# A change to a kernel

A Trainium2 kernel in raw Bass. Each change is traced through the code before it is run; then its result is given, and at the end why.

## The inputs

From the reference program:

~~~python
D_MODEL = 1024
BATCH = 1
SEQ = 256
DEPTH = 2
N_HEADS = 16
HEAD_DIM = D_MODEL // N_HEADS
N_KV_GROUPS = 4
HEADS_PER_GROUP = N_HEADS // N_KV_GROUPS
N_BRANCH = 3
CMP_LEN = 32
CMP_STRIDE = 16
CMP_HIDDEN = 4 * HEAD_DIM
SLC_LEN = 64
SLC_TOP_N = 16
WINDOW = 512
Q_BLOCK = 64
D_FF = 2816
CONV_WIDTH = 3
RMS_EPS = 1e-6
NEG_INF = -1e30
FORCE_SCORE = 1e30
GRID_W = 64
CTX_LEN = 256
N_MIXERS = 3
Q_BLOCK_2 = 128
ROPE_BASE = 10000.0
NORM_EPS = 1e-6
DIFF_DH = 64
DIFF_HEADS = D_MODEL // (2 * DIFF_DH)
GQA_DH = 128
GQA_HEADS = D_MODEL // GQA_DH
GQA_KV_HEADS = max(GQA_HEADS // 4, 1)
GQA_GROUP = GQA_HEADS // GQA_KV_HEADS
GLA_HEADS = 4
GLA_DK = D_MODEL // 2
GLA_DV = D_MODEL
GLA_DK_H = GLA_DK // GLA_HEADS
GLA_DV_H = GLA_DV // GLA_HEADS
GLA_GATE_RANK = 16
GLA_TAU = 16.0
GLA_CHUNK = 64
FFN_HIDDEN = ((8 * D_MODEL // 3 + 255) // 256) * 256
N_A = len(range(0, DEPTH, N_MIXERS))
N_B = len(range(1, DEPTH, N_MIXERS))
N_C = len(range(2, DEPTH, N_MIXERS))
def setup_inputs(seed=0):
    out = dict(first_inputs(seed))
    for name, value in second_inputs(seed + 1).items():
        if name != "x":
            out[name + "_2"] = value
    return out
def setup_inputs(seed=0):
    import zlib
    import numpy as np
    out = dict(_drawn_inputs(seed))
    spreads = {}
    factors = {'ada_b': 2.814,
     'kv_norm_g': 3.07,
     'kv_ada_b': 8.0,
     'cmp_pos': 3.199,
     'ada_b_2': 5.0,
     'norm1_g_2': 8.0,
     'norm2_g_2': 8.0,
     'diff_q_norm_2': 8.0,
     'diff_k_norm_2': 8.0,
     'diff_lambda_q1_2': 64.0,
     'diff_lambda_k1_2': 64.0,
     'diff_lambda_q2_2': 8.0,
     'diff_lambda_k2_2': 8.0,
     'diff_subln_2': 8.0,
     'gqa_q_norm_2': 8.0,
     'gqa_k_norm_2': 8.0}
    for name, (base, spread) in spreads.items():
        noise = np.random.default_rng([zlib.crc32(name.encode()), seed]).standard_normal(out[name].shape)
        drawn = base * np.exp(spread * noise) if base else spread * noise
        out[name] = jnp.asarray(drawn.astype(out[name].dtype))
    for name, factor in factors.items():
        out[name] = (out[name] * factor).astype(out[name].dtype)
    return out
~~~

## The kernel

This version passes the check below. Parts that the changes do not touch are left out, as marked.

~~~python
from contextlib import ExitStack, contextmanager
import concourse.bass as bass
import numpy as np
from concourse import mybir
F32 = mybir.dt.float32
F32R = mybir.dt.float32r
ALU = mybir.AluOpType
ACT = mybir.ActivationFunctionType
AX_X = mybir.AxisListType.X
P = 128
D = 1024
KC = D // P
SEQ = 256
FF = 2816
FC = FF // P
UNIT = 2048
WCOL = UNIT // KC
RING = 3
ADA_RING = 2
EPS = 1e-6
DH = 64
HEADS = 16
GROUPS = 4
R = HEADS // GROUPS
CMP_LEN, CMP_STRIDE = 32, 16
N_CMP = (SEQ - CMP_LEN) // CMP_STRIDE + 1
NB = GROUPS * N_CMP
# ... lines 28 to 36 left out
class Tally:
    def __init__(self, marks=None):
        self.known = marks
        self.marks = {}
        self.now = {}
    def done(self, ins, sem, label=None, by=1):
        ins.then_inc(sem, by)
        self.now[sem.name] = self.now.get(sem.name, 0) + by
        if label is not None:
            assert label not in self.marks, label
            self.marks[label] = self.now[sem.name]
    def at(self, label):
        return 1 if self.known is None else self.known[label]
def trace(nc, t, io, out, stop):
    ctx = ExitStack()
    with ctx:
        def sb(name, shape, dt=F32):
# ... lines 54 to 63 left out
        mid = sb("mid", [P, FC * 512])
        silu_t = sb("silu_t", [P, 2, 512])
        gate_b = sb("gate_b", [P, 2, D])
        diag = sb("diag", [P, 2, 512])
        ident = sb("ident", [P, P])
# ... lines 69 to 79 left out
        bank_all = ctx.enter_context(nc.psum_tensor("bank", [P, 8, 512], F32))
        bank = [bank_all[:, i, :] for i in range(8)]
# ... lines 82 to 93 left out
        ada_col = sem("ada_col")
# ... lines 95 to 105 left out
        pe_s = sem("pe_s")
        dve_s = sem("dve_s")
        act_s = sem("act_s")
        pool_s = sem("pool_s")
# ... lines 110 to 134 left out
        def rv(v):
            return v if v < CMP_AT else v + 1
# ... lines 137 to 172 left out
        def add(kind, w_in, w_out, T, nvec, v0, g_pre, g_post, weight, steps, parts, bsteps, Td=None):
# ... lines 174 to 188 left out
        half, one = 0.5, 1.0
# ... lines 190 to 225 left out
        def has_vec(s, i):
            return s["dv"] or s["nvec"] == 3 or s["nvec"] == 1 and i is None
        def pause_bank(nxt):
# ... lines 229 to 243 stand in the diff
            return nsa_slot["t", i, (nsa_jobs[i][3] + P - 1) // P - 1]
        def slope(g, r):
            return 2.0 ** (-8.0 * (g * R + r + 1) / HEADS)
# ... lines 247 to 249 left out
        ada_first = [ada[:, 0, :], ada[:, 1, :], flat_gate, stage[:, 2, :], mid[:, 0:UNIT], mid[:, 2 * UNIT:3 * UNIT], mid[:, 3 * UNIT:4 * UNIT],
# ... lines 251 to 254 left out
        class Wide:
            def __init__(w, s):
                w.diff = s["kind"] == "diff"
                w.dh = 64 if w.diff else 128
                w.hh = WCOL // w.dh
                w.rope = io["rope64"] if w.diff else io["rope128"]
                w.norms = ("diff_q_norm_2", "diff_k_norm_2") if w.diff else ("gqa_q_norm_2", "gqa_k_norm_2")
# ... lines 262 to 288 left out
        def d_max(J, m_=slice(0, 2)):
# ... lines 290 to 341 left out
        def h_at(buf, s, k, tt, n=1):
# ... lines 343 to 363 left out
        at = [KEEP]
# ... lines 365 to 369 left out
        kT = keep(2, GROUPS, 256).rearrange("p (b g t) -> p b g t", b=2, g=GROUPS)
        vn = keep(2, 2, 256).rearrange("p (b k c) -> p b k c", b=2, k=2)
        kcT = keep(NB)
        vc = keep(GROUPS * DH)
        dist = keep(2, 256).rearrange("p (t s) -> p t s", t=2)
        dist_c = keep(2, N_CMP).rearrange("p (t s) -> p t s", t=2)
        seen_c = keep(2, N_CMP).rearrange("p (t s) -> p t s", t=2)
        kc2 = mid[:, 0:2 * GROUPS * 272].rearrange("p (k g t) -> p k g t", k=2, g=GROUPS)
        blk = mid[:, 2176:2176 + 2 * 16 * NB].rearrange("p (k c n) -> p k c n", k=2, c=16)
        hx, hx2, hx3, hg = (flat_diag[:, k * 256:(k + 1) * 256] for k in range(4))
        gT = hx2.rearrange("p (h n) -> p h n", h=2)
        def blk_in(kv, c):
            o = 2176 + (kv * 16 + c) * NB
            return mid[:, o:o + 64]
# ... lines 384 to 389 left out
        def cmp_weight(q, kv, c):
            dst, cs, _ = [x for x in cmp_places(q, kv) if x[1].start <= c < x[1].stop][0]
            return dst[:, (c - cs.start) * 256:(c - cs.start + 1) * 256]
        qT = mid[:, 2048:4096].rearrange("p (c t) -> p c t", c=KC)
# ... lines 394 to 404 stand in the diff
        iota_t = mid[:, 10240:10496].bitcast(mybir.dt.int32)
        block = ctx.enter_context(nc.Block())
        @block.sync
        def _(sp):
# ... lines 409 to 414 left out
            def load_vec(v, src, j, half, i=None):
                for q in (2 * half, 2 * half + 1):
                    n = rv(v) * VEC_UNITS + q
# ... lines 418 to 443 left out
            def load_cmp(prev, s):
# ... lines 445 to 448 left out
                sp.wait_ge(ada_sum, rv(prev["v"] + prev["nvec"] - 1) + 1)
# ... lines 450 to 480 left out
            for s in subs:
# ... lines 482 to 504 left out
                elif s["kind"] == "conv":
# ... lines 506 to 508 left out
                    for n in range(12):
                        load_unit(u, col_unit(s["w_in"], (1, 2, 0)[n % 3] * D + n // 3 * WCOL), KC)
                        u += 1
                        if n in halves:
                            vi, half = halves[n]
# ... lines 514 to 536 left out
        def _(pool):
# ... lines 538 to 553 left out
            for tt in range(2):
# ... lines 555 to 564 left out
                t.done(g.tensor_copy(dist_c[:, tt, :], iota_t[:, 0:N_CMP]), pool_s, ("distc0", tt))
                pool.wait_ge(pool_s, t.at(("distc0", tt)))
                for buf, fill in ((dist_c, MASKED), (seen_c, 0.0)):
                    last = g.affine_select(out=buf[:, tt, :], in_=buf[:, tt, :], compare_op=ALU.is_ge, fill=fill,
                                           base=-first_end, pattern=[[-CMP_STRIDE, N_CMP]], channel_multiplier=1)
# ... lines 570 to 576 left out
            def lo_pair(s, k, c):
                tag = f"s{s['n']}"
                pool.wait_ge(act_s, t.at((tag, "hi", k, c)))
                hi = h_at(h_hi, s, k, 2 * c, 2).bitcast(F32).rearrange("p (t c) -> p t c", t=2)
# ... lines 581 to 594 stand in the diff
                        for k0, n in groups(s, tt):
                            if not lo_second(s, k0, tt):
                                lo(s, k0, n, tt)
# ... lines 598 to 601 left out
                if s["kind"] == "nsa":
                    nsa_pool(f"s{s['n']}")
        @block.scalar
        def _(act):
            a = nc.scalar
            def split(n, i=None, per=0):
# ... lines 608 to 614 left out
                a.copy(w_hi[:, s, :], stage[:, s, :]).then_inc(hi_done, 1)
            def mid_split(s, j, i=None, first=False):
                T = s["Td"]
                o = s["slots"]
                slot = j % RING
                c = 2 * j * T if i is None else i * (2 * RING * T) + 2 * j * T
                k = 0 if i is None else i * RING
                u = s["u"] + s["units"] + j
                if s["T"] == 512 and j == 0 and i is None:
                    act.wait_ge(w_used, u)
                elif j >= RING or i is not None:
                    act.wait_ge(w_used, u - RING + 1 + k)
# ... lines 627 to 633 stand in the diff
                    act.wait_ge(act_s, t.at((f"s{s['n']}", "o")))
                elif i is None:
                    act.wait_ge(mid_done, s["c"] + (2 * j + 2 if j < RING else 2 * s["bsteps"]))
                a.copy(h_hi[:, o + slot * 2 * T:o + (slot + 1) * 2 * T], mid[:, bass.ds(c, 2 * T)]).then_inc(mhi_done, 1)
            def y_stats(s, tt):
# ... lines 639 to 649 left out
                t.done(a.activation(st(0, tt, 3), st(0, tt, 1), ACT.Sqrt, scale=1.0 / D, bias=st(0, tt, 2)), act_s, (tag, "root", tt))
# ... lines 651 to 673 left out
            def affine(s, k):
                tag = f"s{s['n']}"
                act.wait_ge(pe_s, t.at((tag, "tr", 0, k // 4)))
                t.done(a.activation(h32(s, k, 0), xt(s, 0, k), ACT.Identity, scale=modc[:, s["A"], k:k + 1],
                                    bias=modv[:, mv(s, 0), k:k + 1]), act_s, (tag, "h32", k, 0))
# ... lines 679 to 739 left out
            def table(func):
# ... lines 741 to 744 left out
                else:
                    act.wait_ge(pool_s, t.at("ident"))
# ... lines 747 to 769 left out
            def cmp_act(j):
# ... lines 771 to 773 left out
                elif j == 1:
                    act.wait_ge(pe_s, t.at("cmp_turned"))
                    t.done(a.copy(gT, bank[5][:, 0:256].rearrange("p (h n) -> p h n", h=2)), act_s, "cmp_gT")
                else:
                    act.wait_ge(pe_s, t.at("cmp_out"))
                    a.mul(kcT[0:64, :], bank[6][0:64, 0:NB], 0.5)
                    a.mul(kcT[64:128, :], bank[7][64:128, 0:NB], 0.5)
                    t.done(a.mul(vc[0:N_CMP, :], bank[4][0:N_CMP, 0:GROUPS * DH], 0.5), act_s, "cmp_kept")
            def nsa_act(s, tag):
                u = s["u"]
                act.wait_ge(dve_s, t.at("q_scale"))
                for n in range(4):
                    split(u + n + AHEAD)
                    for q in range(2):
                        act.wait_ge(*unit_part(s, tag, n, q))
                        t.done(a.activation(qT[:, 2 * n + q, :], bank[2 * (n % 2) + q][:, 0:256], ACT.Copy,
                                            scale=q_scale[:, 2 * n + q:2 * n + q + 1]), act_s, (tag, "ev", n, q))
                split(u + 4 + AHEAD)
# ... lines 792 to 801 stand in the diff
                        else:
                            for r in range(R):
# ... lines 804 to 820 stand in the diff
                if w.diff:
                    act.wait_ge(dve_s, t.at((tag, "lsum")))
                    t.done(a.activation(stat[:, 28:30], stat[:, 28:30], ACT.Exp), act_s, (tag, "lexp"))
                for n in range(s["units"] + 1):
                    if n < s["units"]:
                        split(u + n + AHEAD)
                        nt = w.tiles(n)
                        halves = (1, 0) if w.diff and n == 0 else range(nt // 2)
                        for half in halves:
                            act.wait_ge(*unit_part(s, tag, n, half == halves[-1]))
                            b = w.out_bank(n, half)[:, :]
                            if n < w.nk:
                                if 2 <= n:
                                    act.wait_ge(pe_s, t.at((tag, "ut", n - 2)))
                                dst = w.nat(n)[:, half * 512:(half + 1) * 512]
                            else:
                                c0 = (n - w.nk) * WCOL
                                dst = w.v[:, 2 * half:2 * half + 2, c0:c0 + WCOL]
# ... lines 839 to 849 left out
                    if 0 <= i < w.nk:
                        act.wait_ge(pe_s, t.at((tag, "ut", i)))
                        for c in range(2):
                            k = w.tiles(i) * P
                            if w.diff and i == 0 and c == 0:
                                act.wait_ge(*ring_free(rv(s["v"] - 1) * VEC_UNITS + 3))
# ... lines 856 to 861 left out
            def diff_act(s, tag, w):
                jobs = diff_jobs
                for J in range(len(jobs) + 4):
# ... lines 865 to 869 left out
                    if J < len(jobs):
# ... lines 871 to 875 left out
                        for m_ in range(2):
                            ins = a.activation(probs_d[(J + 2) % 4][m_][:, 0:nk], bank[2 * b + m_][:, 0:nk], ACT.Exp,
                                               bias=d_max(J, slice(m_, m_ + 1)), accum_out=d_den(J, m_))
# ... lines 879 to 883 left out
                    if 0 <= J - 4 and jobs[J - 4][1] == 3:
                        h = jobs[J - 4][0]
                        act.wait_ge(pe_s, t.at((tag, "pv", J - 4)))
# ... lines 887 to 900 left out
            def gqa_act(s, tag, w):
                jobs = gqa_jobs
                for J in range(len(jobs) + 3):
# ... lines 904 to 914 left out
                    if 0 <= J - 3 and jobs[J - 3][1] == 1:
                        h = jobs[J - 3][0]
                        act.wait_ge(pe_s, t.at((tag, "pv", J - 3)))
# ... lines 918 to 998 left out
        def _(dve):
# ... lines 1000 to 1006 left out
            def mid_split(s, j, i=None):
                T = s["Td"]
                o = s["slots"]
                slot = j % RING
                c = 2 * j * T if i is None else i * (2 * RING * T) + 2 * j * T
                r = slice(o + slot * 2 * T, o + (slot + 1) * 2 * T)
                dve.wait_ge(mhi_done, s["b"] + j + 1 + (0 if i is None else i * RING))
                v.tensor_tensor(h_lo[:, r], mid[:, bass.ds(c, 2 * T)], h_hi[:, r].bitcast(F32), ALU.subtract).then_inc(mlo_done, 1)
            def vec_row(vi, i=None, z=4):
                dve.wait_ge(ada_used, ring_free(rv(vi) * VEC_UNITS + 3)[1] + (0 if i is None else i * VEC_UNITS))
                v.tensor_copy(ada_row[:, :], bank[z][:, :]).then_inc(ada_rowed, 1)
            def vec_col(vi, i=None, z=5, o=0):
                dve.wait_ge(ada_sum, rv(vi) + 1 + (0 if i is None else i))
                src = bank[z][:, o:o + 16].rearrange("p (c s h) -> p s h c", c=4, s=2)
                for st in range(2):
                    if i is None:
                        dst, b = modv[:, vi, 8 * st:8 * st + 8], cols[:, bias_col(vi):bias_col(vi) + 8]
                    else:
                        flat = modv[:, :, :].rearrange("p v c -> p (v c)")
                        dst = flat[:, bass.ds(i * 16 + (vi * 16 + 8 * st), 8)]
                        b = cols[:, bass.ds(i * 8 + bias_col(vi), 8)]
                    ins = v.tensor_tensor(dst.rearrange("p (h c) -> p h c", h=2), src[:, st], b.rearrange("p (h c) -> p h c", h=2), ALU.add)
                ins.then_inc(ada_col, 1)
            def acc_ops(vi, ks, i=None):
                b = 0 if VECS[vi] < 20 else 1
                for kk in ks:
# ... lines 1033 to 1037 left out
                    if kk == 0:
                        dve.wait_ge(ada_sum, rv(vi) + (0 if i is None else i))
# ... lines 1040 to 1047 left out
            def acc_col(vi, z, i=None):
                dve.wait_ge(ada_sum, rv(vi) + (1 if i is None else i))
# ... lines 1050 to 1058 left out
                ins.then_inc(ada_col, 1)
            def mod_in(s, tag):
                dve.wait_ge(ada_col, max(rv(mv(s, 0)), rv(mv(s, 1))) + 1)
# ... lines 1062 to 1184 left out
            def gate(s, tag, st):
                if st == 0:
                    dve.wait_ge(ada_col, rv(mv(s, 2)) + 1)
# ... lines 1188 to 1223 left out
            def cmp_gelu():
# ... lines 1225 to 1229 left out
                t.done(v.tensor_scalar(hx3, hx2, 0.044715, 1.0, ALU.mult, ALU.add), dve_s, "cmp_poly")
                dve.wait_ge(dve_s, t.at("cmp_poly"))
                t.done(v.tensor_tensor(hx3, hx3, hx, ALU.mult), dve_s, "cmp_gin")
            def cmp_gelu_end():
                dve.wait_ge(act_s, t.at("cmp_tanh"))
                v.scalar_tensor_tensor(out=hg, in0=hx2, scalar=1.0, in1=hx, op0=ALU.add, op1=ALU.mult).then_inc(ada_col, 1)
            def nsa_dve(s, tag):
# ... lines 1237 to 1241 left out
                t.done(v.tensor_scalar(gsig[:, :, :], gsig[:, :, :], 1.0, None, ALU.add), dve_s, (tag, "g1"))
                dve.wait_ge(dve_s, t.at((tag, "g1")))
                t.done(v.reciprocal(gsig[:, :, :], gsig[:, :, :]), dve_s, (tag, "gsig"))
                for tt in range(2):
                    dve.wait_ge(dve_s, t.at((tag, "gsig")))
# ... lines 1247 to 1295 stand in the diff
                        t.done(v.reciprocal(n_stat(i, 3), n_stat(i, 2)), dve_s, (tag, "inv", i))
# ... lines 1297 to 1311 stand in the diff
                        dve.wait_ge(pe_s, t.at((tag, "slot", n)))
# ... lines 1313 to 1318 stand in the diff
                q4 = dh // 4
                dve.wait_ge(tables_landed, 64 if w.diff or subs[0]["kind"] == "gqa" else 128)
                if w.diff:
# ... lines 1322 to 1324 left out
                    t.done(v.reduce_sum(stat[:, 28:30], lam_in[:, 0:4:2, :], AX_X), dve_s, (tag, "lsum"))
                    dve.wait_ge(act_s, t.at((tag, "lexp")))
                    t.done(v.scalar_tensor_tensor(out=NEG_LAM, in0=stat[:, 29:30], scalar=-LAMBDA_INIT, in1=stat[:, 28:29],
                                                  op0=ALU.add, op1=ALU.subtract), dve_s, (tag, "lam"))
# ... lines 1329 to 1384 left out
            def diff_dve(s, tag, w):
# ... lines 1386 to 1389 left out
                for J in range(len(jobs) + 1):
# ... lines 1391 to 1399 left out
                    if 0 <= J - 1:
# ... lines 1401 to 1403 left out
                        dve.wait_ge(act_s, t.at((tag, "exp", i)))
                        t.done(v.reciprocal(d_inv(i), d_den(i, 1)), dve_s, (tag, "inv", i))
                        dve.wait_ge(dve_s, t.at((tag, "inv", i)))
                        t.done(v.scalar_tensor_tensor(out=d_coef(i), in0=d_inv(i), scalar=NEG_LAM, in1=d_den(i, 0), op0=ALU.mult, op1=ALU.mult), dve_s, (tag, "coef", i))
                        dve.wait_ge(dve_s, t.at((tag, "coef", i)))
# ... lines 1409 to 1425 left out
            def gqa_dve(s, tag, w):
                jobs = gqa_jobs
                for J in range(len(jobs) + 1):
# ... lines 1429 to 1434 left out
                    if 0 <= J - 1:
                        i = J - 1
                        b = i % 2
                        dve.wait_ge(act_s, t.at((tag, "exp", i)))
# ... lines 1439 to 1454 left out
            for si, s in enumerate(subs):
# ... lines 1456 to 1465 left out
                if s["kind"] == "ffn":
                    def step(j, i=None):
# ... lines 1468 to 1471 left out
                        for q in range(2):
                            k = 0 if i is None else i * 6
                            dve.wait_ge(silu_done, s["sc"] + 2 * j + q + 1 + k)
# ... lines 1475 to 1479 left out
                            v.tensor_tensor(mid[:, bass.ds(o, T)], silu_t[:, q, 0:T], bank[2 + q][:, 0:T], ALU.mult).then_inc(mid_done, 1)
# ... lines 1481 to 1507 left out
                elif s["kind"] == "conv":
                    w0 = col_at["a_conv"]
                    for j in range(4):
# ... lines 1511 to 1517 left out
                        for q in range(2):
# ... lines 1519 to 1537 left out
                            t.done(v.scalar_tensor_tensor(out=y2, in0=vp[:, 1:257], scalar=w(1), in1=y1, op0=ALU.mult, op1=ALU.add), dve_s, L("y1"))
                            dve.wait_ge(dve_s, t.at(L("y1")))
                            t.done(v.scalar_tensor_tensor(out=y1, in0=vp[:, 2:258], scalar=w(2), in1=y2, op0=ALU.mult, op1=ALU.add), dve_s, L("y2"))
# ... lines 1541 to 1545 left out
                            v.tensor_tensor(mid[:, k * T:(k + 1) * T], y1, bank[6 + q][:, 0:256], ALU.mult).then_inc(mid_done, 1)
# ... lines 1547 to 1551 left out
                elif s["kind"] == "kv":
                    kv_dve(s, tag)
                    continue
                elif s["kind"] == "nsa":
# ... lines 1556 to 1562 stand in the diff
                        mid_split(s, j + 1, i)
                    if i is not None or j + AHEAD < s["bsteps"]:
                        split(s["u"] + s["units"] + j + AHEAD, i, RING)
                    if j == 0 and i is None and s["kind"] in ("nsa", "gqa"):
# ... lines 1567 to 1569 left out
                    if s["kind"] == "conv" and j < 2:
# ... lines 1571 to 1583 left out
        def _(pe):
# ... lines 1585 to 1603 left out
            def vec_sum(vi, i=None, z=5, o=0):
                k = 0 if i is None else i
                if vi or i is not None:
                    pe.wait_ge(ada_col, rv(vi) + k)
                pe.wait_ge(ada_rowed, rowed(rv(vi)) + k)
                for c in range(4):
                    ins = m.matmul(bank[z][:, o + 4 * c:o + 4 * c + 4], ada_row[:, c * P:(c + 1) * P], sel[:, :], start=True, stop=True)
                ins.then_inc(ada_sum, 1)
            def acc_sum(vi, z, i=None):
                pe.wait_ge(acc_s, acc_base(vi) + (8 if i is None else i * 8))
                pe.wait_ge(ada_col, rv(vi) + (0 if i is None else i - 1))
# ... lines 1615 to 1678 left out
            def down(s, tag, after, after_s):
# ... lines 1680 to 1684 left out
                pe.wait_ge(ada_col, rv(s["v"] + (0 if s["kind"] == "conv" else 2 if s["dv"] else s["nvec"] - 1)) + 1)
# ... lines 1686 to 1693 left out
                def products(j, i, tt, kcs=(0, 1), halves=((0, 1),)):
                    slot, ms = (u + j) % RING, j % RING
                    for hs in halves:
                        for kc in kcs:
# ... lines 1698 to 1701 left out
                            for n, (a_, w_) in enumerate(passes):
                                for h in hs:
                                    ins = m.matmul(y_bank(T, tt, h)[:, :], a_[:, r:r + P],
                                                   w_[:, slot, kc * D + h * 512:kc * D + (h + 1) * 512],
# ... lines 1706 to 1709 left out
                def step(j, i):
                    ready(j, i)
                    for tt in range(n_tiles):
                        if s["kind"] == "diff" and j == 0 and tt == 2:
# ... lines 1714 to 1719 stand in the diff
                step(1, None)
                if s["kind"] in ("nsa", "gqa"):
                    gate(s, tag, 0)
# ... lines 1723 to 1776 left out
            def kv_pe(s, tag):
                u, T = s["u"], s["T"]
                for n in range(6):
                    pe.wait_ge(lo_done, u + n + 1)
                    if n == 1:
                        pe.wait_ge(ada_col, rv(subs[s["n"] - 1]["v"] + 4) + 1)
# ... lines 1783 to 1799 left out
            def cmp_first(tag):
# ... lines 1801 to 1804 left out
                pe.wait_ge(pool_s, t.at(lo_mark(subs[4], KC - 1)))
# ... lines 1806 to 1813 left out
            def cmp_turn():
                pe.wait_ge(ada_col, CMP_AT + 1)
# ... lines 1816 to 1830 left out
            def nsa_pe(s, tag):
# ... lines 1832 to 1846 left out
                ins.then_inc(w_used, 1)
                pe.wait_ge(act_s, t.at((tag, "ev", 3, 1)))
                pe.wait_ge(act_s, t.at((tag, "gexp")))
# ... lines 1850 to 1910 stand in the diff
                    if n < s["units"]:
                        pe.wait_ge(lo_done, u + n + 1)
                        nt = w.tiles(n)
                        order = (2, 3, 0, 1) if w.diff and n == 0 else range(nt)
                        if n == 1 and not w.diff:
                            pe.wait_ge(dve_s, t.at(lo_mark(s, s["ks"][-1], s["cs"][1])))
                        for tt in order:
                            half = tt // 2
                            if n >= 2 and tt % 2 == 0 and half < w.tiles(n - 2) // 2:
                                pe.wait_ge(act_s, t.at((tag, "ev", n - 2, half)))
                            ins = rows_product(s, tag, w.out_bank(n, half)[:, tt % 2 * WCOL:(tt % 2 + 1) * WCOL],
# ... lines 1922 to 1926 left out
                            if w.diff and n == 0 and tt == 2:
# ... lines 1928 to 1944 left out
                for J in range(len(jobs) + lag + 1):
                    if J < len(jobs):
                        h, tt, k0 = jobs[J]
                        b = J % 2
                        if J >= 2:
                            pe.wait_ge(act_s, t.at((tag, "exp", J - 2)))
# ... lines 1951 to 1968 left out
                    if w.diff and J == len(jobs) + 2:
                        pe.wait_ge(act_s, t.at((tag, "exp", len(jobs) - 1)))
# ... lines 1971 to 2001 left out
            pe.wait_ge(pool_s, t.at("ident"))
# ... lines 2003 to 2017 left out
            for si, s in enumerate(subs):
                tag = f"s{si}"
                u, c, T = s["u"], s["c"], s["T"]
                def up_step(j, i, parts, banks, first, also=None):
                    k = 0 if i is None else i * 3
                    for part in range(parts):
                        n = u + parts * j + part
                        pe.wait_ge(lo_done, n + 1 + k * parts)
                        for q in range(2):
                            if s["kind"] == "ffn":
                                if part == 0 and (s["sc"] + 2 * j + q >= 2 or i is not None):
                                    pe.wait_ge(silu_done, s["sc"] + 2 * j + q - 1 + 2 * k)
# ... lines 2030 to 2068 left out
                elif s["kind"] == "conv":
                    v0 = s["v"]
                    def early_gate():
                        pe.wait_ge(ada_col, rv(v0) + 1)
# ... lines 2073 to 2105 left out
def rope(dh):
    token = np.arange(SEQ)
    half = dh // 2
# ... lines 2109 to 2116 left out
def kernel(**inputs):
# ... lines 2118 to 2123 left out
    marks = program(bacc.Bacc("TRN2", target_bir_lowering=False, num_devices=1), shapes, None)
# ... lines 2125 to 2128 left out
~~~

## The check

Each version is built for the chip and then run in the instruction-level simulator with its race detector on. The run must end, and the outputs must be finite and agree with the reference within bounds. A version can fail by a data race, a semaphore race, a deadlock, NaN or inf, wrong values, a read of memory that it has not written, or a refusal by the build. The simulator fills memory that was never written with NaN and refuses most reads of bytes that still belong to an earlier tile.

## Change 1, to the kernel above

~~~diff
--- before.py
+++ after.py
@@ -229,15 +229,19 @@
             return 5 if nxt["xb"] == 0 else 2
         def unit_part(s, tag, n, q):
             return (w_used, s["u"] + n + 1) if q else (pe_s, t.at((tag, "pu", n)))
-        nsa_jobs = [(g, tt, br, N_CMP if br == 0 else (tt + 1) * P) for g in range(GROUPS) for tt in range(2) for br in (1, 2, 0)]
+        nsa_jobs = [(g, tt, br, N_CMP if br == 0 else (tt + 1) * P) for g in range(GROUPS)
+                    for tt, br in ((0, 1), (0, 2), (0, 0), (1, 0), (1, 1), (1, 2))]
+        nsa_first = {6 * g + 4 * tt: 2 * g + tt for g in range(GROUPS) for tt in range(2)}
+        nsa_opens = {6 * g + 3 * tt: 2 * g + tt for g in range(GROUPS) for tt in range(2)}
+        nsa_closes = {6 * g + 2 + 3 * tt: 2 * g + tt for g in range(GROUPS) for tt in range(2)}
+        nsa_vec = {2 + 2 * n: (n // 2, n % 2) for n in range(12)}
         nsa_slots = []
-        for J in range(len(nsa_jobs) + 7):
-            if 0 <= J - 2 < len(nsa_jobs):
-                nsa_slots += [("t", J - 2, kt) for kt in range((nsa_jobs[J - 2][3] + P - 1) // P)]
-            if J >= 6 and (J - 6) % 3 == 2:
-                nsa_slots.append(("f", (J - 6) // 3, 0))
+        for J in range(len(nsa_jobs) + 3):
+            if 0 <= J - 3 < len(nsa_jobs):
+                nsa_slots += [("t", J - 3, kt) for kt in range((nsa_jobs[J - 3][3] + P - 1) // P)]
+            if J - 1 in nsa_vec and nsa_vec[J - 1][1]:
+                nsa_slots.append(("v", nsa_vec[J - 1][0], 0))
         nsa_slot = {x: n for n, x in enumerate(nsa_slots)}
-        nsa_vec = {2 + 2 * n: (n // 2, n % 2) for n in range(12)}
         def after_kv(s):
             return s["n"] > 0 and subs[s["n"] - 1]["kind"] == "kv"
         def last_slot(i):
@@ -394,11 +398,20 @@
         probs = [a.rearrange("p (r s) -> p r s", r=R) for a in
                  (gate_b[:, 0, :], gate_b[:, 1, :], diag[:, :, :].rearrange("p h d -> p (h d)"),
                   silu_t[:, :, :].rearrange("p h d -> p (h d)"))]
-        o_sum = [mid[:, o:o + 256] for o in (5120, 5376)]
-        o_add = [mid[:, o:o + 256] for o in (9700, 9956)]
         def n_stat(J, f):
             o = J % 8 * 32 + f * 4
             return w2[:, :, :].rearrange("p k d -> p (k d)")[:, o:o + R]
+        def nsa_probs(J):
+            g, tt, br, _ = nsa_jobs[J]
+            if br == 0:
+                return mid[:, 5120 + 64 * tt:5184 + 64 * tt].rearrange("p (r s) -> p r s", r=R)
+            return probs[2 * tt + br - 1]
+        def nsa_score(J, r):
+            g, tt, br, nk = nsa_jobs[J]
+            o = 256 + 16 * tt if br == 0 else (br - 1) * nk
+            return bank[r][:, o:o + nk]
+        def o_bank(K):
+            return bank[6][64 * (K % 2):64 * (K % 2) + 64, :]
         pT = [mid[:, o:o + 1024].rearrange("p (k n) -> p k n", k=2) for o in (10240, 4096)]
         assert at[0] <= 9700
         conv_t = mid[:, 9700:9700 + 2 * 258].rearrange("p (q t) -> p q t", q=2)
@@ -581,14 +594,11 @@
                 dst = h_at(h_lo, s, k, 2 * c, 2).rearrange("p (t c) -> p t c", t=2)
                 t.done(g.tensor_tensor(dst, h32_pair(k), hi, ALU.subtract), pool_s, (tag, "lo", k, c))
             def nsa_pool(tag):
-                for i, (g_, tt, br, nk) in enumerate(nsa_jobs):
-                    if br == 1:
-                        continue
-                    k, c = i // 3, i // 3 * 2 + i % 3 - 1
-                    pool.wait_ge(dve_s, t.at((tag, "omul", i)))
-                    if br == 0:
-                        pool.wait_ge(pool_s, t.at((tag, "add", c - 1)))
-                    t.done(g.tensor_tensor(o_sum[k % 2], o_sum[k % 2], o_add[c % 2], ALU.add), pool_s, (tag, "add", c))
+                for J, (g_, tt, br, nk) in enumerate(nsa_jobs):
+                    pool.wait_ge(dve_s, t.at((tag, "coef", J)))
+                    pr = nsa_probs(J)[:, :, 0:nk]
+                    cf = n_stat(J, 4).unsqueeze(2).broadcast_to([P, R, nk])
+                    t.done(g.tensor_tensor(pr, pr, cf, ALU.mult), pool_s, (tag, "scaled", J))
             for s in subs:
                 if s["T"] == 256:
                     for tt in range(2):
@@ -627,7 +637,7 @@
                 if s["kind"] == "diff" and j == 0:
                     act.wait_ge(act_s, t.at((f"s{s['n']}", "evo", 1)))
                 elif s["kind"] == "nsa":
-                    act.wait_ge(dve_s, t.at((f"s{s['n']}", "evac", nsa_slot["f", 2 * j + 1, 0])))
+                    act.wait_ge(act_s, t.at((f"s{s['n']}", "o", 2 * j + 1)))
                 elif s["kind"] == "gqa" and j == 0:
                     act.wait_ge(act_s, t.at((f"s{s['n']}", "evO", 1)))
                 elif s["kind"] not in ("ffn", "conv"):
@@ -792,10 +802,10 @@
                 act.wait_ge(w_used, u + 5)
                 t.done(a.activation(gsig[:, :, :], bank[0][:, 0:96].rearrange("p (t c) -> p t c", t=2), ACT.Exp, scale=-1.0), act_s, (tag, "gexp"))
                 jobs = nsa_jobs
-                for J in range(len(jobs) + 3):
+                for J in range(len(jobs) + 5):
                     if J < len(jobs):
                         g, tt, br, nk = jobs[J]
-                        pr = probs[J % 4]
+                        pr = nsa_probs(J)
                         act.wait_ge(dve_s, t.at((tag, "bias", J)))
                         if br == 0:
                             ins = a.activation(pr[:, :, 0:nk], pr[:, :, 0:nk], ACT.Exp, scale=-1.0)
@@ -804,17 +814,23 @@
                                 ins = a.activation(pr[:, r, 0:nk], pr[:, r, 0:nk], ACT.Exp, scale=-1.0,
                                                    bias=n_stat(J, 0)[:, r:r + 1], accum_out=n_stat(J, 1)[:, r:r + 1])
                         t.done(ins, act_s, (tag, "exp", J))
-                    if 0 <= J - 2 < len(jobs):
-                        i = J - 2
-                        g, tt, br, nk = jobs[i]
+                    if 0 <= J - 3 < len(jobs):
+                        i = J - 3
+                        w = min(P, jobs[i][3])
+                        n = nsa_slot["t", i, 0]
                         if i >= 2:
                             act.wait_ge(pe_s, t.at((tag, "pv", i - 2)))
-                        for kt in range(1):
-                            n = nsa_slot["t", i, kt]
-                            w = min(P, nk - kt * P)
-                            act.wait_ge(pe_s, t.at((tag, "slot", n)))
-                            t.done(a.copy(pT[i % 2][0:w, kt, :], bank[4 + n % 2][0:w, :]), act_s, (tag, "evac", n))
-                    if J == len(jobs) + 2:
+                        act.wait_ge(pe_s, t.at((tag, "slot", n)))
+                        t.done(a.copy(pT[i % 2][0:w, 0, :], bank[4 + n % 2][0:w, :]), act_s, (tag, "evac", n))
+                    if J - 5 in nsa_closes:
+                        K = nsa_closes[J - 5]
+                        g, tt = K // 2, K % 2
+                        act.wait_ge(pe_s, t.at((tag, "pv", J - 5)))
+                        for e in range(2):
+                            o = mid[64 * e:64 * e + 64, 0:2048].rearrange("p (c t) -> p c t", c=KC)[:, 2 * g:2 * g + 2, tt * P:(tt + 1) * P]
+                            ins = a.copy(o, o_bank(K).rearrange("p (c e q) -> p e c q", c=2, e=2)[:, e])
+                        t.done(ins, act_s, (tag, "o", K))
+                    if J == 12:
                         mid_split(s, 0)
             def wide_act(s, tag):
                 w, u = Wide(s), s["u"]
@@ -1247,49 +1263,34 @@
                     ins = v.tensor_scalar(gsig[:, tt, 0:HEADS], gsig[:, tt, 0:HEADS], seen_c[:, tt, 0:1], None, ALU.mult)
                 t.done(ins, dve_s, (tag, "gates"))
                 jobs = nsa_jobs
-                for J in range(len(jobs) + 8):
-                    if 0 <= J - 4 < len(jobs):
-                        i = J - 4
-                        g, tt, br, nk = jobs[i]
-                        k, c = i // 3, i // 3 * 2 + i % 3 - 1
-                        dve.wait_ge(pe_s, t.at((tag, "pv", i)))
-                        if J - 2 in nsa_vec and nsa_vec[J - 2][1]:
-                            vec_col(s["v"] + nsa_vec[J - 2][0], z=6, o=256)
-                        if br == 1:
-                            dst = o_sum[k % 2]
-                            if k >= 2:
-                                dve.wait_ge(pe_s, t.at((tag, "slot", nsa_slot["f", k - 2, 0])))
-                        else:
-                            dst = o_add[c % 2]
-                            if c >= 2:
-                                dve.wait_ge(pool_s, t.at((tag, "add", c - 2)))
-                        cf = n_stat(i, 4).unsqueeze(2).broadcast_to([P, R, DH])
-                        dve.wait_ge(dve_s, t.at((tag, "coef", i)))
-                        t.done(v.tensor_tensor(dst.rearrange("p (r d) -> p r d", r=R),
-                                               bank[6][:, 0:256].rearrange("p (r d) -> p r d", r=R), cf, ALU.mult), dve_s, (tag, "omul", i))
+                for J in range(len(jobs) + 3):
+                    if J - 2 in nsa_vec and nsa_vec[J - 2][1]:
+                        vi = nsa_vec[J - 2][0]
+                        vec_col(s["v"] + vi, z=4 + nsa_slot["v", vi, 0] % 2)
                     if J < len(jobs):
                         g, tt, br, nk = jobs[J]
-                        pr = probs[J % 4]
+                        pr = nsa_probs(J)
                         d = dist_c[:, tt, :] if br == 0 else dist[:, tt, 0:nk]
-                        dve.wait_ge(pe_s, t.at((tag, "s", J)))
-                        if J >= 4:
-                            dve.wait_ge(pe_s, t.at((tag, "slot", last_slot(J - 4))))
+                        if J >= 6:
+                            dve.wait_ge(pe_s, t.at((tag, "slot", last_slot(J - 6))))
                         for r in range(R):
-                            sc = bank[2 * (J % 2) + r % 2][:, r // 2 * 256:r // 2 * 256 + nk]
-                            ins = v.tensor_tensor_reduce(out=pr[:, r, 0:nk], in0=sc, in1=d, scale=-slope(g, r), scalar=3.0e38,
+                            dve.wait_ge(pe_s, t.at((tag, "s", 2 * g + (tt if br else 0), r)))
+                            ins = v.tensor_tensor_reduce(out=pr[:, r, 0:nk], in0=nsa_score(J, r), in1=d, scale=-slope(g, r), scalar=3.0e38,
                                                          op0=ALU.add, op1=ALU.min, accum_out=n_stat(J, 0)[:, r:r + 1])
-                        t.done(ins, dve_s, (tag, "least", J) if br == 0 else (tag, "bias", J))
+                            t.done(ins, dve_s, (tag, "least", J, r))
                         if br == 0:
-                            dve.wait_ge(dve_s, t.at((tag, "least", J)))
+                            dve.wait_ge(dve_s, t.at((tag, "least", J, R - 1)))
                             least = n_stat(J, 0).unsqueeze(2).broadcast_to([P, R, nk])
                             t.done(v.tensor_tensor(pr[:, :, 0:nk], pr[:, :, 0:nk], least, ALU.subtract), dve_s, (tag, "bias", J))
+                        else:
+                            t.marks[(tag, "bias", J)] = t.at((tag, "least", J, R - 1))
                     if 0 <= J - 1 < len(jobs):
                         i = J - 1
                         g, tt, br, nk = jobs[i]
                         dve.wait_ge(act_s, t.at((tag, "exp", i)))
                         den = n_stat(i, 1)
                         if br == 0:
-                            t.done(v.reduce_sum(den, probs[i % 4][:, :, 0:nk], AX_X), dve_s, (tag, "den", i))
+                            t.done(v.reduce_sum(den, nsa_probs(i)[:, :, 0:nk], AX_X), dve_s, (tag, "den", i))
                             dve.wait_ge(dve_s, t.at((tag, "den", i)))
                         t.done(v.tensor_scalar(n_stat(i, 2), den, 1e-30, None, ALU.max), dve_s, (tag, "dmax", i))
                         dve.wait_ge(dve_s, t.at((tag, "dmax", i)))
@@ -1297,15 +1298,8 @@
                         dve.wait_ge(dve_s, t.at((tag, "inv", i)))
                         gate_ = gsig[:, tt, br * HEADS + g * R:br * HEADS + (g + 1) * R]
                         t.done(v.tensor_tensor(n_stat(i, 4), n_stat(i, 3), gate_, ALU.mult), dve_s, (tag, "coef", i))
-                    if J >= 7 and (J - 7) % 3 == 2:
-                        k = (J - 7) // 3
-                        g, tt, _, _ = jobs[3 * k]
-                        n = nsa_slot["f", k, 0]
-                        dve.wait_ge(pe_s, t.at((tag, "slot", n)))
-                        o = mid[:, 0:2048].rearrange("p (c t) -> p c t", c=KC)[:, 2 * g:2 * g + 2, tt * P:(tt + 1) * P]
-                        t.done(v.tensor_copy(o, bank[4 + n % 2][:, 0:256].rearrange("p (c t) -> p c t", c=2)), dve_s, (tag, "evac", n))
-                    if 0 <= J - 2 < len(jobs) and jobs[J - 2][3] > P:
-                        i = J - 2
+                    if 0 <= J - 3 < len(jobs) and jobs[J - 3][3] > P:
+                        i = J - 3
                         n = nsa_slot["t", i, 1]
                         if i >= 2:
                             dve.wait_ge(pe_s, t.at((tag, "pv", i - 2)))
@@ -1313,6 +1307,8 @@
                         t.done(v.tensor_copy(pT[i % 2][:, 1, :], bank[4 + n % 2][:, :]), dve_s, (tag, "evac", n))
                     if J in nsa_vec and nsa_vec[J][1]:
                         vec_row(s["v"] + nsa_vec[J][0], z=7)
+                    if J == 14:
+                        mid_split(s, 0)
             def wide_dve(s, tag):
                 w, u = Wide(s), s["u"]
                 dh, hh = w.dh, w.hh
@@ -1556,7 +1552,7 @@
                     nsa_dve(s, tag)
                 elif s["kind"] in ("diff", "gqa"):
                     wide_dve(s, tag)
-                if s["kind"] not in ("ffn", "conv") or T == 512:
+                if s["kind"] in ("diff", "gqa") or T == 512:
                     mid_split(s, 0)
                 def turn_over(j, i):
                     if i is not None or j + 1 < s["bsteps"]:
@@ -1714,6 +1710,8 @@
                             pe.wait_ge(act_s, t.at((tag, "o")))
                         if s["kind"] == "conv" and j == 0 and tt == 1:
                             pe.wait_ge(mid_done, s["c"] + 8)
+                        if s["kind"] == "nsa" and j == 0 and tt == 1:
+                            pe.wait_ge(act_s, t.at((tag, "o", 2 * GROUPS - 1)))
                         ins = products(j, i, tt)
                     ins.then_inc(w_used, 1)
                 step(0, None)
@@ -1850,61 +1848,62 @@
                 jobs = nsa_jobs
                 def free_slot(n):
                     if n >= 2:
-                        pe.wait_ge(dve_s if nsa_slots[n - 2][0] == "f" or nsa_slots[n - 2][2] else act_s, t.at((tag, "evac", n - 2)))
-                for J in range(len(jobs) + 7):
-                    if J < len(jobs):
+                        what, i, kt = nsa_slots[n - 2]
+                        if what == "v":
+                            pe.wait_ge(ada_col, rv(s["v"] + i) + 1)
+                        else:
+                            pe.wait_ge(dve_s if kt else act_s, t.at((tag, "evac", n - 2)))
+                for J in range(len(jobs) + 4):
+                    if J in nsa_first:
+                        K = nsa_first[J]
                         g, tt, br, nk = jobs[J]
-                        if J >= 2:
-                            pe.wait_ge(dve_s, t.at((tag, "bias", J - 2)))
                         for r in range(R):
                             half, c = 64 * (r % 2), 2 * g + r // 2
-                            keys = kcT[half:half + 64, g * N_CMP:(g + 1) * N_CMP] if br == 0 else kT[half:half + 64, br - 1, g, 0:nk]
-                            ins = m.matmul(bank[2 * (J % 2) + r % 2][:, r // 2 * 256:r // 2 * 256 + nk],
-                                           qT[half:half + 64, c, tt * P:(tt + 1) * P], keys, start=True, stop=True)
-                        t.done(ins, pe_s, (tag, "s", J))
+                            if J:
+                                pe.wait_ge(dve_s, t.at((tag, "least", J - 1, r)))
+                            ins = m.matmul(bank[r][:, 0:2 * nk].rearrange("p (b n) -> p b n", b=2), qT[half:half + 64, c, tt * P:(tt + 1) * P],
+                                           kT[half:half + 64, :, g, 0:nk], start=True, stop=True)
+                            if tt == 0:
+                                for tc in range(2):
+                                    ins = m.matmul(bank[r][:, 256 + 16 * tc:256 + 16 * tc + N_CMP], qT[half:half + 64, c, tc * P:(tc + 1) * P],
+                                                   kcT[half:half + 64, g * N_CMP:(g + 1) * N_CMP], start=True, stop=True)
+                            t.done(ins, pe_s, (tag, "s", K, r))
                     if J in nsa_vec:
                         vi, half = s["v"] + nsa_vec[J][0], nsa_vec[J][1]
                         if not half and vi > s["v"]:
                             pe.wait_ge(ada_rowed, rowed(rv(vi - 1)))
                         vec_acc(vi, half, z0=7)
-                    if 0 <= J - 2 < len(jobs):
-                        i = J - 2
+                    if 0 <= J - 3 < len(jobs):
+                        i = J - 3
                         g, tt, br, nk = jobs[i]
-                        pe.wait_ge(act_s, t.at((tag, "exp", i)))
+                        pe.wait_ge(pool_s, t.at((tag, "scaled", i)))
                         for kt in range((nk + P - 1) // P):
                             n = nsa_slot["t", i, kt]
                             w = min(P, nk - kt * P)
                             free_slot(n)
                             for r in range(R):
-                                ins = m.transpose(bank[4 + n % 2][0:w, r * P:(r + 1) * P], probs[i % 4][:, r, kt * P:kt * P + w], ident[:, :])
+                                ins = m.transpose(bank[4 + n % 2][0:w, r * P:(r + 1) * P], nsa_probs(i)[:, r, kt * P:kt * P + w], ident[:, :])
                             t.done(ins, pe_s, (tag, "slot", n))
-                    if 0 <= J - 3 < len(jobs):
-                        i = J - 3
+                    if J - 1 in nsa_vec and nsa_vec[J - 1][1]:
+                        n = nsa_slot["v", nsa_vec[J - 1][0], 0]
+                        free_slot(n)
+                        vec_sum(s["v"] + nsa_vec[J - 1][0], z=4 + n % 2)
+                    if 0 <= J - 4 < len(jobs):
+                        i = J - 4
                         g, tt, br, nk = jobs[i]
+                        K = 2 * g + tt
+                        n_kt = (nk + P - 1) // P
                         pe.wait_ge(act_s, t.at((tag, "evac", nsa_slot["t", i, 0])))
-                        if nk > P:
+                        if n_kt > 1:
                             pe.wait_ge(dve_s, t.at((tag, "evac", nsa_slot["t", i, 1])))
-                        if i:
-                            pe.wait_ge(dve_s, t.at((tag, "omul", i - 1)))
-                        if J - 1 in nsa_vec and nsa_vec[J - 1][1]:
-                            vec_sum(s["v"] + nsa_vec[J - 1][0], z=6, o=256)
-                        n_kt = (nk + P - 1) // P
-                        for r in range(R):
-                            for kt in range(n_kt):
-                                w = min(P, nk - kt * P)
-                                vals = vc[0:w, g * DH:(g + 1) * DH] if br == 0 else vn[:, br - 1, kt, g * DH:(g + 1) * DH]
-                                ins = m.matmul(bank[6][:, r * DH:(r + 1) * DH], pT[i % 2][0:w, kt, r * P:(r + 1) * P], vals,
-                                               start=(kt == 0), stop=(kt == n_kt - 1))
+                        if i in nsa_opens and K >= 2:
+                            pe.wait_ge(act_s, t.at((tag, "o", K - 2)))
+                        for kt in range(n_kt):
+                            w = min(P, nk - kt * P)
+                            vals = vc[0:w, g * DH:(g + 1) * DH] if br == 0 else vn[:, br - 1, kt, g * DH:(g + 1) * DH]
+                            ins = m.matmul(o_bank(K), vals, pT[i % 2][0:w, kt, :], start=(i in nsa_opens and kt == 0),
+                                           stop=(i in nsa_closes and kt == n_kt - 1), tile_position=(0, 64 * (K % 2)))
                         t.done(ins, pe_s, (tag, "pv", i))
-                    if J >= 6 and (J - 6) % 3 == 2:
-                        k = (J - 6) // 3
-                        n = nsa_slot["f", k, 0]
-                        pe.wait_ge(pool_s, t.at((tag, "add", 2 * k + 1)))
-                        free_slot(n)
-                        for c in range(2):
-                            ins = m.transpose(bank[4 + n % 2][:, c * P:(c + 1) * P], o_sum[k % 2][:, c * P:(c + 1) * P], ident[:, :])
-                        t.done(ins, pe_s, (tag, "slot", n))
-                pe.wait_ge(dve_s, t.at((tag, "evac", len(nsa_slots) - 1)))
             def wide_pe(s, tag):
                 w, u = Wide(s), s["u"]
                 for n in range(s["units"] + 1):
~~~

### Trace

1. Hunks in order.
   - `nsa_jobs` is reordered to (0,1),(0,2),(0,0),(1,0),(1,1),(1,2) per group. `nsa_first`, `nsa_opens` and `nsa_closes` are new, and `nsa_slots` drops "f" and gains "v".
   - `o_sum` and `o_add` go. `nsa_probs`, `nsa_score` and `o_bank` (bank 6 halves) come; branch 0 probabilities sit at mid 5120..5247.
   - Pool now scales the probabilities in place by `n_stat(J, 4)`.
   - The ACT `mid_split` waits on "o" in `act_s`.
   - ACT runs its exps, evacuations at lag 3, output copies at lag 5, and `mid_split` at J == 12.
   - DVE loses the omul and "f" evacuation, marks "least" per r, and writes the "bias" mark directly.
   - DVE `mid_split` moves to J == 14, and the trailing call is now only for diff, gqa or T == 512.
   - `down` gains a wait on "o" 7.
   - PE writes merged scores, transposes at lag 3, and accumulates PV transposed in bank 6.

2. Maps. For g = 0, jobs 0..5 are (0,1),(0,2),(0,0),(1,0),(1,1),(1,2). `nsa_first` is {0:0, 4:1}, opens are {0:0, 3:1}, closes are {2:0, 5:1}. Job 4 has tt = 1, nk = 256, so K = 1 writes 2*256 = 512 columns, exactly one bank. K = 0 writes 2*128 = 256 columns plus 256..270 and 272..286 with N_CMP = 15. The score maps fit.

3. Do K = 1 scores destroy compressed scores still needed? At J = 4 PE waits `("least", 3, r)`; job 3 is (tt 1, br 0), the last reader of 272..286. At J = 6 PE waits least 5, the last reader of K = 1. DVE waits `(tag, "s", 2 * g + (tt if br else 0), r)`, giving 0 for job 3 and 1 for jobs 4 and 5. Every group repeats this. `start=True` on several outputs in one bank clears bits and leaves data, and none of these outputs accumulates, so the scores are right.

4. Slots. PE emits "t" slots of J-3, then the "v" slot when J-1 is an odd vector half; the list builder has the same order. `free_slot` waits `ada_col` for "v", and the vec_col in DVE reads bank 4 + n % 2, the bank that `vec_sum` wrote. Slots pair up.

5. Probability buffers. Index 2*tt+br-1 repeats every six jobs; DVE at J >= 6 waits `last_slot(J - 6)`. `n_stat` repeats every eight jobs, and that slot follows Pool's "scaled" of J-6, hence of J-8 in Pool order with PE waiting on it. The reuse distance is covered.

6. Pool operands. `pool.wait_ge(dve_s, t.at((tag, "coef", J)))` follows exp J, since DVE waits exp before "den"/"dmax". All operands are SBUF, so the GpSimd bar on PSUM is respected. PE waits "scaled" before transposing. The chain holds provided exp itself is correctly placed.

7. PV accumulation. K even uses partitions 0..63 of bank 6, K odd 64..127. The first matmul of an opening job has start, later ones none. The Trainium skill's PSUM page states that the cleared region is the bank times the written quadrants, so the other half's open group keeps its bits. K >= 2 waits "o" K-2. ACT may read one half while PE writes the other; that page allows different quadrants of one bank. `tile_position=(0, 64 * (K % 2))` matches the output start. This closes.

8. Early `mid_split`. ACT at J = 12 needs "o" 1, issued at J-5 = 5, that is J = 10, so ACT does not wait on its own future. DVE at J = 14 waits `mhi_done`, which needs ACT through J = 12. ACT at 12 needs bias 12 and PV 5 or 6, which DVE has supplied before its J = 14 call. PV 7 and earlier need DVE up to trip 10. No cycle appears. What else uses the `h_hi` and `h_lo` slots then lies in omitted lines.

9. The mark for "bias". Which value does ACT get in `act.wait_ge(dve_s, t.at((tag, "bias", J)))`? In `Tally`, `at` is `return 1 if self.known is None else self.known[label]`, and `done` records the real running count `self.now[sem.name]`. `kernel` first calls `program(bacc.Bacc(...), shapes, None)`, so in that pass `known` is None. The new line is `t.marks[(tag, "bias", J)] = t.at((tag, "least", J, R - 1))`. In that pass the right side is 1, so the recorded mark is 1 for every job with br != 0. The old code recorded it by `t.done(..., (tag, "bias", J))` with the true count.

10. Is the value corrected in the building pass? There `known` is the first pass's marks. The direct assignment computes the true count into the new `t.marks`, but ACT reads `self.known[(tag, "bias", J)]`, which is 1. Only a further pass fed with those second marks would repair it. Lines 2125 to 2128 are omitted; nothing printed shows a third pass.

11. Consequence for J = 0. `dve_s` reached 1 long before, at "q_scale", which ACT itself waited on. ACT finishes "gexp" and issues `a.activation(pr[:, r, 0:nk], ..., bias=n_stat(J, 0)...)` at once. DVE, after "gexp", has "g1", "gsig", the gates and four `tensor_tensor_reduce` still to run into `probs[0]` and `n_stat(0, 0)`. No other wait on ACT's path covers job 0; its first evacuation wait comes at J = 3. So DVE writes of `probs[0]` are unordered with ACT's read and in-place write.

12. Extent. Job 1 is the same. Job 2 has br 0 and a true "bias" through `t.done`, so ACT stalls there. Job 4 again waits for 1 only, and so do 5, 6, 7. DVE does wait on exp later, and ACT's wait of 1 is already met, so nothing hangs; the error is a missing order, giving stale minima and scores in exp and a race over `probs` and the stats in `w2`. Stale values might also give inf, yet the unordered pair is there on every schedule.

13. Remaining: the "o" 7 wait in `down` orders the final two channels, placed before tt == 1 of step 0; earlier chunks are covered by `mid_split` waits. No further fault is needed.

14. Ranking. Steps 9 to 11 are certain on the printed lines: sixteen branch jobs have a wait of 1. Wrong values would follow from the same cause but are met after the unordered accesses. An omitted pass or consistency check at the end of `kernel` is the only doubt. The forecast is a data race between DVE's bias writes and ACT's exps.

Verdict before the run: it fails with a data race (chance of passing: 6 in 100).

### Result

The version failed with a data race.

~~~text
RaceCondition: Single-core race (core 0)
WRITE(gate_b) without proper synchronization with prior op WRITE(gate_b) which is Activation instruction #423, but this WRITE is only synchronized with Activation instructions through #422.
Prior Instruction I-2555 : ACT Activation wait:S[dve_s]>=1 out=[dt.float32@gate_b_set:[[2048, 128], [1, 128]], dt.float32@w2_set+4:[[256, 128], [1, 1]]] in=[dt.float32@gate_b_set:[[2048, 128], [1, 128]], dt.float32@w2_set:[[256, 128], [1, 1]], -1, 0] func=ActivationFunctionType.Exp 
Current Instruction I-6126 : DVE TENSOR_TENSOR_REDUCE_ADD_MIN wait:S[pe_s]>=52 out=[dt.float32@gate_b_set:[[2048, 128], [1, 128]], dt.float32@w2_set:[[256, 128], [1, 1]]] in=[dt.float32@bank_set:[[4096, 128], [1, 128]], dt.float32@mid_set+9020:[[11264, 128], [1, 128]], 300000000000000000000000000000000000000, -0.7071067811865476] isa_opcode=174 verify=True op_name=TENSOR_TENSOR_REDUCE_ADD_MIN rd1_en=True subdim=0 shape=CustomDveShape.TTSS imm2=0.0 row=1 perf_max=0 stateful=False 
~~~

## Trying a fix

Steps 9 to 11 found this. I-2555 is the exp of job 0, r = 0, waiting for `dve_s` >= 1. I-6126 is DVE's bias write for the same row: `gate_b`, `w2` offset 0, scale -2**-0.5. The alias must copy the recorded count, not the placeholder from `t.at`.

~~~diff
--- before.py
+++ after.py
@@ -1284,5 +1284,5 @@
                             t.done(v.tensor_tensor(pr[:, :, 0:nk], pr[:, :, 0:nk], least, ALU.subtract), dve_s, (tag, "bias", J))
                         else:
-                            t.marks[(tag, "bias", J)] = t.at((tag, "least", J, R - 1))
+                            t.marks[(tag, "bias", J)] = t.marks[(tag, "least", J, R - 1)]
                     if 0 <= J - 1 < len(jobs):
                         i = J - 1
~~~

`done` has just recorded "least" for r = R - 1, so both passes give "bias" its true count, and each exp follows its four bias writes. No increment is added, so all other counts stay. The real waits close no cycle: bias J needs scores of trip J or earlier and slots of J - 6. The risk is a fault the race hid, in the early `mid_split` or the halves of bank 6 against omitted lines; a pass is the likelier outcome. Chance of passing: 80 in 100.

The patched version passed the check.

The run confirms that the copied count orders each exp after its bias writes, and that the early `mid_split` and the bank 6 halves raise no complaint; the patched version was not run on a chip. The patch cures the fault. It adds no wait and no increment and gives up no part of the change. No other printed line sets a mark by hand.

## Why change 1 failed

The rule comes from the code: a mark must hold the real count, as `done` stores `self.now[sem.name]`. The version before the change was protected because it used `t.done(ins, dve_s, ... (tag, "bias", J))`, which recorded that count in either pass.

A chip would be harmed: the Trainium skill's architecture page says engines run independently and unsynchronized access to shared memory is a real hazard. ACT could exponentiate bytes DVE has not written (not run).

The trace in hindsight. Steps 9 to 11 decided it.

One step has a wrong number. Step 8 says "ACT at 12 needs bias 12 and PV 5 or 6". At J = 12 the evacuation has i = 9 and waits `("pv", i - 2)`, which is PV 7; J-5 = 7 is not in `nsa_closes`. The step's next sentence on PV 7 still covers it.

Step 13 gives the "o" 7 wait in `down` a wrong purpose. Step 0 multiplies only the first two channels, and the final two are ordered by ACT's `mid_split` at j = 3, which itself waits on "o" 2 * j + 1 = 7. The wait before tt == 1 more likely keeps PE from overwriting bank 6 before ACT has copied `o_bank(7)`, as the conv wait beside it seems to do for `bank[6 + q]`; `y_bank` is not printed, so this is inferred.

Step 10 rested on omitted lines for the absence of a third pass; the wait of 1 in the built program settles that doubt. Step 8 also left the `h_hi` and `h_lo` slots open, and the run of the patched version shows no checker complaint there. Step 11's order of DVE work after "gexp" rests partly on left-out lines, though the missing wait does not.

To carry over. When a two-pass builder's wait values come from recorded marks, check that every mark set by hand takes a count really recorded in that pass, not a lookup that returns a placeholder in the first pass.
